# Transformer block with gated linear attention, product-key experts and latent attention

A Trainium2 kernel in Tile, and a series of changes to it. Each change is traced through the code, then its result is given.

The kernel processes 512 tokens of width 1024, in four blocks of 128, plus 256 context tokens; projection operands are split into `hi` and `lo` float32r parts so that three matmuls stand for one float32 product. After gated linear attention and neighbourhood attention comes an expert layer. Its first `NDENSE` = 3 blocks take a dense path: `s_part` computes Gelu scores for each of 128 groups `e`, the first `NSP` results are spilled to the DRAM tile `sd`, one-hot matmuls build the selection weights in `gd`, and the dense loop multiplies the two into `W` and accumulates `v_part` in six PSUM banks `po`. The fourth block takes `gather`: GpSimd fetches expert rows by indirect DMA and the vector engine accumulates them into `acc`, paced by `run_gather` between the selection and dense steps. Tile assigns the slots and inserts the waits, `tc.issue_after` adds order edges on an engine, and two further attention branches and gated output projections follow on `h2T`, made from the residual `xt`.

## The inputs

The reference program's inputs, by name, type and shape:

~~~text
x: float32 [1, 512, 1024]
c: float32 [1, 1024]
ctx: float32 [1, 256, 1024]
c_ctx: float32 [1024]
w_mod: float32 [1, 1024, 6144]
b_mod: float32 [1, 6144]
norm1: float32 [1, 1024]
norm2: float32 [1, 1024]
w_in: float32 [1, 1024, 4096]
w_out: float32 [1, 1024, 1024]
na_rpb: float32 [1, 8, 15, 31]
hg_lb: float32 [2, 2, 512]
hg_norm: float32 [1, 512]
peer_wq: float32 [1, 1024, 2048]
peer_keys: float32 [1, 8, 2, 128, 128]
peer_u: float32 [1, 16384, 1024]
peer_v: float32 [1, 16384, 1024]
norm_f: float32 [1024]
c_2: float32 [1, 1024]
positions_2: int32 [1, 512]
w_ada_2: float32 [1, 1024, 3072]
b_ada_2: float32 [1, 3072]
norm_gain_2: float32 [1, 1024]
w_in_2: float32 [1, 1024, 5280]
q_norm_gain_2: float32 [1, 384]
w_uq_2: float32 [1, 384, 768]
kv_norm_gain_2: float32 [1, 256]
w_ukv_2: float32 [1, 256, 1024]
w_branch_a_2: float32 [1, 512, 1024]
w_branch_b_2: float32 [1, 512, 1024]
w_out_2: float32 [1, 1024, 1024]
final_norm_gain_2: float32 [1024]
~~~

## The kernel

This version passes the check below. Parts that the changes do not touch are left out, as marked.

~~~python
import math
from contextlib import ExitStack
import numpy as np
import concourse.bass as bass
import concourse.tile as tile
from concourse import mybir
from concourse.masks import make_identity
F32 = mybir.dt.float32
I32 = mybir.dt.int32
U32 = mybir.dt.uint32
AF = mybir.ActivationFunctionType
OP = mybir.AluOpType
AX = mybir.AxisListType
PSUM = bass.MemoryType.PSUM
P = 128
T = 512
L = 256
TC = T + L
D = 1024
KT = D // P
NB = T // P
EPS = 1e-6
NEG = -1e30
GW = 256
NA_W = ((0, 2), (0, 3), (1, 3), (2, 2))
def _cols(w, width=GW):
    k, n = w.shape
    return w.reshape(k // P, P, n // width, width).transpose(2, 1, 0, 3).reshape(n // width, P, (k // P) * width)
def _pcol(v):
    v = v.reshape(-1, v.shape[-1])
    return v.reshape(v.shape[0], -1, P).transpose(2, 0, 1).reshape(P, -1)
# ... lines 32 to 52 left out
def layout(i):
# ... lines 54 to 93 left out
    rope[64:, 0] = np.tile(inv, 4)
    rope[64:, 1] = np.tile(np.concatenate([-np.ones(16), np.ones(16)]), 2)
# ... lines 96 to 104 left out
    f["smask"] = np.concatenate([t >= s, t < s], axis=1).astype(np.float32)
    return {k: np.ascontiguousarray(v) for k, v in f.items()}
F32R = mybir.dt.float32r
DRAM = bass.MemoryType.DRAM
BF16 = mybir.dt.bfloat16
NDENSE = 3
NS = 6
NSP = 88
PRE = 52
GEN = 3
GR = 1
G0 = 4
G1 = G0 + GR * 4 * NDENSE
BORDER = (3, 0, 1, 2)
NLIST = 8
HOLD = (34, 44, 51)
LAST = 4
MOD_ORDER = (0, 5, 1, 6, 2, 7, 3, 4)
EARLY = 3
NAB = 3
def program(tc, a, out, tap=None):
    nc = tc.nc
    V, S, G, PE, DMA = nc.vector, nc.scalar, nc.gpsimd, nc.tensor, nc.sync
    top = ExitStack()
    def pool(es, name, bufs=1, space=None, side=None):
        kw = dict(name=name, bufs=bufs)
        if space is not None:
            kw["space"] = space
        if side is not None:
            kw["side"] = side
        if space is not DRAM:
            kw["reuse_waits"] = "tile"
        return es.enter_context(tc.tile_pool(**kw))
    def raw(t, off, dims):
        return bass.AP(tensor=t.tensor, offset=t.offset + off, ap=[t.ap[0]] + [list(d) for d in dims])
    def dbg(name, t):
        if tap is not None and name in tap:
            DMA.dma_start(tap[name], t)
# ... lines 143 to 145 left out
    ident = cp.tile([P, P], F32, name="ident")
    make_identity(nc, ident)
    ones = cp.tile([P, 2], F32, name="ones")
    V.memset(ones, 1.0)
    mhalf = cp.tile([P, 1], F32, name="mhalf")
    V.memset(mhalf, -0.5)
    vecs = cp.tile([P, 125], F32, name="vecs")
    n1T, ng2T, bmT, baT, qgT, kgT, lbT, n2T, nfT = (
        vecs[:, x:y] for x, y in ((0, 8), (8, 16), (16, 64), (64, 88), (88, 91), (91, 93), (93, 109), (109, 117), (117, 125)))
    cs = cp.tile([P, KT, 3], F32, name="cs")
# ... lines 156 to 158 left out
    def mm(ps, lhs, rhs, first=True, last=True):
        last_mm[0] = PE.matmul(ps, lhs, rhs, start=first, stop=last)
    class Split:
        def __init__(self, hi, lo):
            self.hi, self.lo = hi, lo
    class Chunks:
        def __init__(self, n):
            self.t = [None] * n
        def __getitem__(self, ix):
            return self.t[ix[1]][:, ix[2]]
    def split(src, hi, lo, ehi=None, elo=None):
        (ehi or S.copy)(hi, src)
        (elo or V.tensor_tensor)(lo, src, hi.bitcast(F32), op=OP.subtract)
    def wload(name, j, k=KT):
        his, los = [], []
        for k0 in range(0, k, 4):
            n = min(4, k - k0)
            r = wpool["w"].tile([P, 4, GW], F32, name="wr")[:, :n, :]
            DMA.dma_start(r.rearrange("p k n -> p (k n)"), a[name][j][:, k0 * GW:(k0 + n) * GW])
            hi = wpool["w"].tile([P, 4, GW], F32R, name="wh")[:, :n, :]
            lo = wpool["w"].tile([P, 4, GW], F32R, name="wl")[:, :n, :]
            split(r, hi, lo)
            his += [hi[:, i, :] for i in range(n)]
            los += [lo[:, i, :] for i in range(n)]
        return Split(his, los)
    def proj_T(ps, w, m0, m, x, n0, n, k=KT):
        ms, ns = slice(m0, m0 + m), slice(n0, n0 + n)
        for kt in range(k):
            mm(ps[:m, :n], w.hi[kt][:, ms], x.hi[:, kt, ns], kt == 0, False)
            mm(ps[:m, :n], w.hi[kt][:, ms], x.lo[:, kt, ns], False, False)
            mm(ps[:m, :n], w.lo[kt][:, ms], x.hi[:, kt, ns], False, kt == k - 1)
    def proj_N(ps, x, t0, w, n=GW, k=KT):
        ts = slice(t0, t0 + P)
        for kt in range(k):
            mm(ps[:, :n], x.hi[:, kt, ts], w.hi[kt][:, :n], kt == 0, False)
            mm(ps[:, :n], x.hi[:, kt, ts], w.lo[kt][:, :n], False, False)
            mm(ps[:, :n], x.lo[:, kt, ts], w.hi[kt][:, :n], False, kt == k - 1)
    def rsqrt_mean(dst, ss, n):
        w = ss.shape[-1]
        V.tensor_scalar(dst, ss, 1.0 / n, EPS, op0=OP.mult, op1=OP.add)
        G.tensor_tensor(dst, dst, mhalf.to_broadcast([P, w]), op=OP.pow)
    def rstd_of(src, scr):
        ss = sm.tile([P, 1], F32, name="ss")
        S.activation(scr, src, AF.Square, accum_out=ss)
        r = sm.tile([P, 1], F32, name="rstd")
        rsqrt_mean(r, ss, D)
        return r
    cvec = cp.tile([P, 3 * KT + 32], F32, name="cvec")
# ... lines 207 to 211 left out
    pick = cp.tile([P, 32], F32, name="pick")
    V.reduce_sum(pick, ident.rearrange("p (g c) -> p c g", g=4), axis=AX.X)
    modT = cp.tile([P, 9, KT], F32, name="modT")
    def gemv_rows(ps, w, k0):
        for i in range(4):
            mm(ps[32 * i:32 * i + 32, :], cvec[:, 3 * (k0 + i):3 * (k0 + i) + 32], w[:, i, :], k0 == 0, k0 == 4)
    def gemv_T(pl, ps_pool, wname, part, v, slot, bias, tag="pm", share=False):
        for h2 in range(2):
            ps = ps_pool.tile([P, 512], F32, name=tag)
            for h in range(2):
                hf = 2 * h2 + h
                for k0 in (0, 4):
                    w = wpool["w"].tile([P, 4, GW], F32, name="wr") if share else pl.tile([P, 4, GW], F32, name="wg", bufs=2)
                    DMA.dma_start(w.rearrange("p k n -> p (k n)"), a[wname][4 * part + hf][:, k0 * GW:(k0 + 4) * GW])
                    gemv_rows(ps[:, h * GW:(h + 1) * GW], w, k0)
            row = pl.tile([P, 512], F32, name="row", bufs=1)
            S.copy(row, ps)
            ps = ps_pool.tile([P, 512], F32, name=tag)[:, :KT].rearrange("p (k o) -> p k o", o=2)
# ... lines 230 to 232 left out
    def bcast(ps_pool, dst, colT):
        for hf in range(2):
            ps = ps_pool.tile([P, 512], F32, name="pm")
            for k in range(4):
                mm(ps[:, k * P:(k + 1) * P], colT[:, 4 * hf + k:4 * hf + k + 1].to_broadcast([P, P]), ident)
            S.copy(dst[:, hf * 512:(hf + 1) * 512], ps)
    def to_hT(srcs, x, off, A_, B_, tp, stg):
        n = len(srcs) * P
        for kt in range(KT):
            ps = tp.tile([P, 512], F32, name="tp")
            for j, s_ in enumerate(srcs):
                PE.transpose(ps[:, j * P:(j + 1) * P], s_[:, kt * P:(kt + 1) * P], ident)
            t = stg.tile([P, 512], F32, name="hf", bufs=2)
            S.activation(t[:, :n], ps[:, :n], AF.Identity, bias=B_[:, kt:kt + 1], scale=A_[:, kt:kt + 1])
            split(t[:, :n], x.hi[:, kt, off:off + n], x.lo[:, kt, off:off + n], V.tensor_copy, V.tensor_tensor)
    eY = ExitStack()
    yp = pool(eY, "yT", side="right")
    yT = yp.tile([P, KT, T], F32, name="yT")
    class Turns:
        def __init__(self, *pools):
            self.pools, self.n = pools, 0
        def tile(self, *args, **kw):
            self.n += 1
            return self.pools[self.n % len(self.pools)].tile(*args, **kw)
# ... lines 257 to 263 left out
    hT = Split(hp.tile([P, KT, TC], F32R, name="hTh"), hp.tile([P, KT, TC], F32R, name="hTl"))
    with ExitStack() as es:
# ... lines 266 to 268 left out
        mrow = st.tile([P, 2 * D], F32, name="mrow", bufs=1)
        for i, j in enumerate(MOD_ORDER):
            if 1 <= i <= NB:
                t = st.tile([P, D], F32, name="xin", bufs=4)
                DMA.dma_start(t, a["x"][(i - 1) * P:i * P, :])
                xs.append(t)
            ps = pg.tile([P, 512], F32, name=f"pg{i % 2}")
            for k0 in (0, 4):
                w = st.tile([P, 4, GW], F32, name="wm", bufs=6)
# ... lines 278 to 280 left out
        for b in range(2):
            t = st.tile([P, D], F32, name="cin", bufs=2)
            DMA.dma_start(t, a["ctx"][b * P:(b + 1) * P, :])
            xs.append(t)
        pt = pg.tile([P, 2 * KT, 2], F32, name="pt")
        for j in range(2 * KT):
            mm(pt[:, j, :], mrow[:, j * P:(j + 1) * P], pick[:, 0:2])
        mx = [cp.tile([P, 2 * KT], F32, name=f"mx{v}") for v in range(2)]
# ... lines 289 to 291 left out
        for t in xs:
            scr = st.tile([P, D], F32, name="scr", bufs=2)
# ... lines 294 to 297 left out
    cosT = cp.tile([P, T], F32, name="cosT")
    with ExitStack() as eh:
        st = pool(eh, "ropes", 1)
        po32 = st.tile([P, T], I32, name="po32")
        DMA.dma_start(po32[64:P], a["pos"].to_broadcast([64, T]))
        rp = st.tile([P, 2], F32, name="rp")
        DMA.dma_start(rp, a["rope"])
        ang = st.tile([P, T], F32, name="ang")
# ... lines 306 to 309 left out
        PIB = 3.1415925
        for lo_, hi_, sh in ((96, P, 0.0), (64, 96, 0.25)):
            nf = st.tile([P, T], F32, name="nf")[lo_:hi_]
            ni = st.tile([P, T], I32, name="ni")[lo_:hi_]
# ... lines 314 to 329 left out
    kT = kvp.tile([P, 4, TC], F32, name="kT")
    vp = kvp.tile([P, 6, 512], F32, name="vp")
    lb0 = cp.tile([P, 8], F32, name="lb0")
    lb1 = cp.tile([P, 8], F32, name="lb1")
    z0, z1 = lbT[:, 0:8], lbT[:, 8:16]
    lm = sm.tile([P, 8], F32, name="lbm")
# ... lines 336 to 344 left out
    with ExitStack() as es:
        gp = pool(es, "gla")
        g2 = pool(es, "gla2", 2)
        lev = gp.tile([P, 7, P], I32, name="lev")
# ... lines 349 to 351 left out
        for p in range(2):
            Fs = [g2.tile([P, 2, TC], F32, name="F") for _ in range(2)]
            for d in range(2):
                w = wload("w_in", 8 + 2 * d + p)
                for h in range(2):
                    F_ = Fs[h]
                    for n0, n in ((0, T), (T, L)):
                        ps = pm.tile([P, 512], F32, name="pm")
# ... lines 360 to 365 left out
            for h in range(2):
                ps = pm.tile([P, 512], F32, name="pm")
                proj_T(ps, w, h * P, P, hT, 0, T)
                Qr = g2.tile([P, T], F32, name="Qr")
# ... lines 370 to 372 left out
            vn = gp.tile([P, 6, GW], F32, name="vn")
            w = wload("w_in", 12 + p)
            for t in range(6):
                ps = pm.tile([P, 512], F32, name="pm")
                proj_N(ps, hT, t * P, w)
                S.copy(vn[:, t, :], ps[:, :GW])
            hgnB = gp.tile([P, GW], F32, name="hgnB")
            DMA.dma_start(hgnB, a["hgn"][:, p * GW:(p + 1) * GW].to_broadcast([P, GW]))
            gs = gp.tile([P, NB, GW], F32, name="gs")
            w = wload("w_in", 14 + p)
            for t in range(NB):
                ps = pm.tile([P, 512], F32, name="pm")
# ... lines 385 to 388 left out
            for h in range(2):
                F_, Qr = Fs[h], Qrs[h]
                vh = vn[:, :, h * P:(h + 1) * P]
                K_ = g2.tile([P, 2, TC], F32, name="K")
                Q_ = g2.tile([P, 2, T], F32, name="Q")
# ... lines 394 to 396 left out
                A_ = g2.tile([P, NB, P], F32, name="A")
                K0 = g2.tile([P, T], F32, name="Kx")
                V.tensor_add(K0, K_[:, 0, :T], K_[:, 1, :T])
                ps = pA.tile([P, NB, P], F32, name="pA")
# ... lines 401 to 405 left out
                for k in range(7):
                    h_ = 1 << k
                    b2 = 2 * h_
                    Kx = g2.tile([P, T], F32, name="Kx")
# ... lines 410 to 413 left out
                    ps = pA.tile([P, NB, P], F32, name="pA")
# ... lines 415 to 423 left out
                    tn = gp.tile([P, 2, nt // 2], F32, name=f"tot{k}")
# ... lines 425 to 429 left out
                St = gp.tile([P, 2, NB, P], F32, name="St")
                for d in range(2):
                    chunks = [4, 5] + ([0, 1, 2] if d == 0 else [3, 2, 1])
                    kn = g2.tile([P, 5, P], F32, name="kn")
                    ps = pA.tile([P, NB, P], F32, name="pA")
                    ps2 = pA.tile([P, NB, P], F32, name="pA")
# ... lines 436 to 439 left out
                    ps = pA.tile([P, NB, P], F32, name="pA")
# ... lines 441 to 449 left out
                ss = sm.tile([P, NB], F32, name="hss")
                rs = sm.tile([P, NB], F32, name="hrs")
                scr = gp.tile([P, P], F32, name="hscr")
                po = pO.tile([P, NB, P], F32, name="pO")
# ... lines 454 to 461 left out
                yn = gp.tile([P, NB, P], F32, name="yn")
                for c in range(NB):
                    V.scalar_tensor_tensor(yn[:, c, :], po[:, c, :], rs[:, c:c + 1], gs[:, c, h * P:(h + 1) * P], op0=OP.mult, op1=OP.mult)
                ps = tp.tile([P, 512], F32, name="tp")
# ... lines 466 to 468 left out
    def vproj(j):
        w = wload("w_in", 4 + j)
        cs_ = slice(j * GW, (j + 1) * GW)
        for t in range(6):
            ps = pm.tile([P, 512], F32, name="pm")
# ... lines 474 to 477 left out
            vt = kvp.tile([P, GW], F32, name="vt", bufs=2)
# ... lines 479 to 483 left out
    def kproj(j):
        w = wload("w_in", 2 + j)
        for m in range(2):
            ps = pm.tile([P, 512], F32, name="pm")
            proj_T(ps, w, m * P, P, hT, 0, T)
            S.copy(kT[:, 2 * j + m, :T].rearrange("p (b r c) -> p b r c", r=8, c=16), ps.rearrange("p (r b c) -> p b r c", b=4, c=16))
            ps = pm.tile([P, 512], F32, name="pm")
            proj_T(ps, w, m * P, P, hT, T, L)
            S.copy(kT[:, 2 * j + m, T:], ps[:, :L])
# ... lines 493 to 496 left out
    with ExitStack() as es:
# ... lines 498 to 500 left out
        qT = np_.tile([P, 4, T], F32, name="qT")
        def qproj(j):
            w = wload("w_in", j)
            for m in range(2):
                ps = pm.tile([P, 512], F32, name="pm")
                proj_T(ps, w, m * P, P, hT, 0, T)
                S.mul(qT[:, 2 * j + m, :].rearrange("p (b r c) -> p b r c", r=8, c=16), ps.rearrange("p (r b c) -> p b r c", b=4, c=16), 0.125)
# ... lines 508 to 513 left out
        HH = [slice(0, 64), slice(64, P)]
        for hp2 in range(4):
            pv = pV.tile([P, 4, P], F32, name="pv")
            sums = n2.tile([P, 8], F32, name="sums")
            bts = []
            for hh in range(2):
                bt = n2.tile([P, 2304], F32, name="nab", bufs=NAB)
                DMA.dma_start(bt, a["nab"][2 * hp2 + hh])
                bts.append(bt)
            for qb in (0, 1, 3, 2):
# ... lines 524 to 527 left out
                pss = [pS.tile([P, 1024], F32, name="pS") for _ in range(2)]
# ... lines 529 to 532 left out
                for hh in range(2):
                    sc = n2.tile([P, 640], F32, name="sc", bufs=4)
                    mx_ = sm.tile([P, 1], F32, name="mx")
# ... lines 536 to 538 left out
                    pT = n2.tile([P, 5, P], F32, name="pT", bufs=4)
                    gw = 4 if nk == 2 else 3
                    for g0 in range(0, nk + 2, gw):
                        m = min(gw, nk + 2 - g0)
                        pt = tp.tile([P, 512], F32, name="tp")
# ... lines 544 to 554 left out
            rs_ = pm.tile([P, 512], F32, name="pm")
# ... lines 556 to 558 left out
            rn = n2.tile([P, T], F32, name="rn")
# ... lines 560 to 564 left out
            if hp2 < 3:
                part = 2 + hp2
                gemv_T(gv, pm, "w_mod", part, 0, part, bmT[:, part * 8:part * 8 + 8])
        V.scalar_tensor_tensor(modT[:, 4, :], modT[:, 4, :], 1.0, n2T, op0=OP.add, op1=OP.mult)
    dbg("yT", yT)
    eH.close()
    ND = NDENSE
    nd = ND * P
    dpx = pool(top, "dramx", 1, DRAM)
    x1d = dpx.tile([NB, P, D], F32, name="x1d")
    eWB = ExitStack()
    wpool["w"] = pool(eWB, "weightsM", 4)
    hq = pool(eWB, "hTB")
    h2T = Split(hq.tile([P, KT, T], F32R, name="h2h"), hq.tile([P, KT, T], F32R, name="h2l"))
    eM = ExitStack()
    dp = pool(eM, "dram", 1, DRAM)
    gd = dp.tile([32, P, ND * 4, P], F32, name="gd")
    sd = dp.tile([NSP, P, ND * P], F32, name="sd")
    mp = pool(eM, "mid")
    gt2T = modT[:, 5, :]
    h2g = {b: mp.tile([P, D], F32, name=f"h2_{b}") for b in range(ND, NB)}
    idx = {b: mp.tile([P, P], I32, name=f"idx{b}") for b in range(ND, NB)}
    gate = {b: mp.tile([P, P], F32, name=f"gate{b}") for b in range(ND, NB)}
    selT = [mp.tile([P, 3, P], F32, name=f"selT{b}") for b in range(ND)]
    ior = mp.tile([P, P], F32, name="ior")
    def h2_of(b, x):
        t = h2g[b] if b in h2g else st.tile([P, D], F32, name="h2t")
        r = rstd_of(x, t)
        V.scalar_tensor_tensor(t, x, r, A2, op0=OP.mult, op1=OP.mult)
        V.tensor_add(t, t, B2)
        c0 = b * P
        for g in range(2):
            ps = tp.tile([P, 512], F32, name="tp").rearrange("p (k c) -> p k c", k=4)
            for k in range(4):
                kt = 4 * g + k
                PE.transpose(ps[:, k, :], t[:, kt * P:(kt + 1) * P], ident)
            hi, lo = (x_[:, 4 * g:4 * g + 4, c0:c0 + P] for x_ in (h2T.hi, h2T.lo))
            S.copy(hi, ps)
            V.tensor_tensor(lo, ps, hi.bitcast(F32), op=OP.subtract)
    sbuf = pool(eM, "sbufS", NS)
    pS = pool(eM, "pS3", 2, PSUM)
    with ExitStack() as es:
# ... lines 607 to 609 left out
        A2 = st.tile([P, D], F32, name="A2", bufs=1)
        B2 = st.tile([P, D], F32, name="B2", bufs=1)
        yS = Split(st.tile([P, KT, T], F32R, name="yh", bufs=1), st.tile([P, KT, T], F32R, name="yl", bufs=1))
        gt1 = st.tile([P, D], F32, name="gt1", bufs=1)
        bcast(pm, gt1, modT[:, 2, :])
        xt = [st.tile([P, D], F32, name=f"x{b}", bufs=1) for b in range(NB)]
# ... lines 616 to 619 left out
        for j in range(4):
# ... lines 621 to 625 left out
            for b in range(NB):
                ps = pm.tile([P, 512], F32, name="pm")
                proj_N(ps, yS, b * P, w)
                t = st.tile([P, GW], F32, name="t1")
# ... lines 630 to 636 left out
    def s_part(e, elo=None):
        u_ = wpool["w"].tile([P, KT, P], F32, name="wr")
        DMA.dma_start(u_.rearrange("p a b -> p (a b)"), a["uT"][e])
        hi = wpool["w"].tile([P, KT, P], F32R, name="wh")
        lo = wpool["w"].tile([P, KT, P], F32R, name="wl")
        split(u_, hi, lo, S.copy, elo)
        ps = pS.tile([P, 512], F32, name="pS3")
        for kt in range(KT):
            mm(ps[:, :nd], hi[:, kt, :], h2T.hi[:, kt, :nd], kt == 0, False)
            mm(ps[:, :nd], hi[:, kt, :], h2T.lo[:, kt, :nd], False, False)
            mm(ps[:, :nd], lo[:, kt, :], h2T.hi[:, kt, :nd], False, kt == KT - 1)
        r = sbuf.tile([P, nd], F32, name="S")
        S.activation(r, ps[:, :nd], AF.Gelu)
        return r
# ... lines 651 to 653 left out
    nfB = ug.tile([P, D], F32, name="nfB")
    DMA.dma_start(nfB, a["rows"][0:1, :].to_broadcast([P, D]))
    S.activation(nfB, nfB, AF.Square)
    gt2 = ug.tile([P, D], F32, name="gt2")
    acc = {b: ug.tile([P, D], F32, name=f"pacc{b}") for b in range(ND, NB)}
    eU = ExitStack()
    up = pool(eU, "uv", 4)
    ux = pool(eU, "uvx", 1)
    dts = {b: ux.tile([P, P], F32, name=f"dts{b}") for b in range(ND, NB)}
    for b in acc:
        V.memset(acc[b], 0.0)
    GRP = 2
    def gather(b, j0):
        tl = []
        for j in range(j0, j0 + GRP):
            uv = up.tile([P, 2 * D], F32, name="uv")
            G.indirect_dma_start(out=uv, out_offset=None, in_=a["uv"], in_offset=bass.IndirectOffsetOnAxis(ap=idx[b][:, j:j + 1], axis=0))
            V.scalar_tensor_tensor(uv[:, :D], uv[:, :D], 1.0, h2g[b], op0=OP.mult, op1=OP.mult, accum_out=dts[b][:, j:j + 1])
            tl.append(uv)
        ds_ = dts[b][:, j0:j0 + GRP]
        S.activation(ds_, ds_, AF.Gelu)
        V.tensor_mul(ds_, ds_, gate[b][:, j0:j0 + GRP])
        for j in range(j0, j0 + GRP):
            V.scalar_tensor_tensor(acc[b], tl[j - j0][:, D:], dts[b][:, j:j + 1], acc[b], op0=OP.mult, op1=OP.add)
    todo = [(b, j0) for b in range(ND, NB) for j0 in range(0, P, GRP)]
    prog = [0]
    def run_gather(upto):
        for k in range(prog[0], min(upto, len(todo))):
            gather(*todo[k])
        prog[0] = max(prog[0], upto)
    eR = ExitStack()
    tp = pool(eR, "tp2", 1, PSUM)
    pm = pool(eR, "pm2", 4, PSUM)
    rb = pool(eR, "routeb")
    r2 = rb
    keysT = rb.tile([P, 16, P], F32, name="keysT")
    DMA.dma_start(keysT.rearrange("p a b -> p (a b)"), a["keysT"])
    ior32 = rb.tile([P, P], I32, name="ior32")
    G.iota(ior32, pattern=[[1, P]], base=0, channel_multiplier=0)
    V.tensor_copy(ior, ior32)
    iob = rb.tile([P, 16, 16], BF16, name="iob")
    V.tensor_copy(iob, ior[:, :16, None].to_broadcast([P, 16, 16]))
    zer = rb.tile([P, P], F32, name="zer")
    V.memset(zer, 0.0)
    def top16(src, w, val, pos):
        t = r2.tile([P, P], F32, name="mr", bufs=1)[:, :w]
        V.max(val[:, 0:8], src)
        V.max_index(pos[:, 0:8], val[:, 0:8], src)
        V.match_replace(t, val[:, 0:8], src, -3e38)
        V.max(val[:, 8:16], t)
        V.max_index(pos[:, 8:16], val[:, 8:16], t)
    REG = ((0, 1, 16, 0), (1, 3, 8, 16), (4, 4, 4, 40), (8, 8, 1, 56))
    svs = [rb.tile([P, 16, 16], F32, name=f"sv{b}") for b in range(NB)]
    sis = [rb.tile([P, 16, 16], U32, name=f"si{b}") for b in range(NB)]
    def routing(b):
        sv, si = svs[b], sis[b]
        sif = r2.tile([P, 8, 2, 16], BF16, name="sif")
        V.tensor_copy(sif.rearrange("p a b c -> p (a b) c"), si)
        cand = r2.tile([P, 8, 64], F32, name="cand")
# ... lines 713 to 717 left out
        tv = r2.tile([P, 8, 16], F32, name="tv")
        ti = r2.tile([P, 8, 16], U32, name="ti")
# ... lines 720 to 723 left out
        for lim in (16, 40, 56):
            m_ = rb.tile([P, P], U32, name=f"msk{lim}")
            V.tensor_scalar(m_, tp_, lim, None, op0=OP.is_ge)
            ms.append(m_)
        ab = r2.tile([P, 2, P], F32, name="ab")
        V.memset(ab[:, 0], 0.0)
        V.tensor_copy(ab[:, 1], tp_)
        for i, (sh, sub, msk) in enumerate(((3, 1.0, 7), (2, 6.0, 3))):
            u = rb.tile([P, P], U32, name="du")
            f_ = rb.tile([P, P], F32, name="df")
# ... lines 734 to 736 left out
            u = rb.tile([P, P], U32, name="du")
            f_ = rb.tile([P, P], F32, name="df")
# ... lines 739 to 741 left out
        f_ = rb.tile([P, P], F32, name="df")
# ... lines 743 to 745 left out
        abb = r2.tile([P, 2, 8, 16], BF16, name="abb")
        V.tensor_copy(abb.rearrange("p s h k -> p s (h k)"), ab)
        sel = []
        for s_ in range(2):
            eq = r2.tile([P, 8, 16, 16], BF16, name="eq", bufs=1)
            V.tensor_tensor(eq, abb[:, s_][:, :, None, :].to_broadcast([P, 8, 16, 16]), iob[:, None].to_broadcast([P, 8, 16, 16]), op=OP.is_equal)
            V.tensor_tensor(eq, eq, sif[:, :, s_, :][:, :, :, None].to_broadcast([P, 8, 16, 16]), op=OP.mult)
            for w in (8, 4, 2):
                V.tensor_tensor(eq[:, :, 0:w, :], eq[:, :, 0:w, :], eq[:, :, w:2 * w, :], op=OP.add)
            t = r2.tile([P, 8, 16], F32, name=f"sel{s_}")
            V.tensor_tensor(t, eq[:, :, 0, :], eq[:, :, 1, :], op=OP.add)
            sel.append(t.rearrange("p a b -> p (a b)"))
        tm = r2.tile([P, 8, 16], F32, name="tm")
        V.tensor_tensor(tm, tv, tv[:, :, 0:1].to_broadcast([P, 8, 16]), op=OP.subtract)
        S.activation(tm, tm, AF.Exp)
        ts_ = r2.tile([P, 8], F32, name="ts")
        V.reduce_sum(ts_, tm, axis=AX.X)
        V.reciprocal(ts_, ts_)
        gt_ = gate[b] if b in gate else r2.tile([P, P], F32, name="gt_")
        V.tensor_tensor(gt_.rearrange("p (h k) -> p h k", k=16), tm, ts_[:, :, None].to_broadcast([P, 8, 16]), op=OP.mult)
        if b in idx:
            V.scalar_tensor_tensor(sel[0], sel[0], 128.0, sel[1], op0=OP.mult, op1=OP.add)
            V.tensor_copy(idx[b], sel[0])
        else:
            ps = tp.tile([P, 512], F32, name="tp").rearrange("p (k c) -> p k c", k=4)
            with tc.issue_after(after[HOLD[b]].ins):
                for j, t in enumerate((sel[0], sel[1], gt_)):
                    PE.transpose(ps[:, j, :], t, ident)
            S.copy(selT[b], ps[:, :3, :])
    for j in range(8):
        qT = r2.tile([P, 2, T], F32, name="pqT", bufs=2)
        w = wload("wq", j)
        for m in range(2):
            ps = pm.tile([P, 512], F32, name="pm")
# ... lines 780 to 782 left out
        for i in BORDER:
            ps = pm.tile([P, 512], F32, name="pm")
            for m in range(2):
                mm(ps[:, m * P:(m + 1) * P], qT[:, m, i * P:(i + 1) * P], keysT[:, 2 * j + m, :])
            sc = r2.tile([P, 2, P], F32, name="rsc", bufs=NLIST)
# ... lines 788 to 807 left out
    with ExitStack() as es:
# ... lines 809 to 811 left out
        for b in range(ND):
            i1_, i2_, g_ = (selT[b][:, k, :] for k in range(3))
            for tg in range(4):
                for e in range(PRE + GEN * (4 * b + tg), PRE + GEN * (4 * b + tg + 1)):
                    DMA.dma_start(sd[e], s_part(e))
                stg = gg.tile([P, P, 32], F32, name="stg")
                for t8 in range(0, 32, 8):
                    ts = slice(tg * 32 + t8, tg * 32 + t8 + 8)
                    bc = lambda z: z[:, ts][:, :, None].to_broadcast([P, 8, P])
                    iob8 = ior[:, None, :].to_broadcast([P, 8, P])
                    Rh = oh.tile([P, 8, P], F32, name="Rh")
                    ri = V.tensor_tensor(Rh, iob8, bc(i1_), op=OP.is_equal)
                    Lq = oh.tile([P, 8, P], F32, name="Lq")
                    Lh = Lq
                    V.tensor_tensor(Lq, iob8, bc(i2_), op=OP.is_equal)
                    if t8 == 24:
                        V.tensor_tensor(Lh, Lq, bc(g_), op=OP.mult)
                    else:
                        for j in range(8):
                            S.activation(Lh[:, j, :], Lq[:, j, :], AF.Copy, scale=g_[:, tg * 32 + t8 + j:tg * 32 + t8 + j + 1])
                    for t4 in range(0, 8, 4):
                        ps = pG.tile([P, 4, P], F32, name="pG")
                        for j in range(4):
                            mm(ps[:, j, :], Lh[:, t4 + j, :], Rh[:, t4 + j, :])
                        S.copy(stg[:, :, t8 + t4:t8 + t4 + 4], ps.rearrange("p t i -> p i t"))
                with tc.issue_after(ri.ins):
                    run_gather(G0 + GR * (b * 4 + tg + 1))
                DMA.dma_start(gd[:, :, b * 4 + tg, :].rearrange("q p x -> p q x"), stg.rearrange("p (q i) t -> p q (i t)", i=4))
    Ss = {}
    order = []
    fresh = list(range(NSP, P))
    for e in range(0, NSP, 4):
        order += list(range(e, e + 4))
        k = (P - NSP) * (e + 4) // NSP // 4 * 4
        while NSP + k > fresh[0] if fresh else False:
            order.append(fresh.pop(0))
# ... lines 848 to 852 left out
    with ExitStack() as es:
        d2 = pool(eU, "dense2", 2)
        tail = []
        def v_part(bl, z):
            n, Wh, Wl, vh, vl = z
            for b in bl:
                bs = slice(b * P, (b + 1) * P)
                for hf in range(2):
                    hs = slice(hf * 512, (hf + 1) * 512)
                    mm(po[b, hf], Wh[:, bs], vh[:, hs], n == 0, False)
                    mm(po[b, hf], Wh[:, bs], vl[:, hs], False, False)
                    mm(po[b, hf], Wl[:, bs], vh[:, hs], False, n == P - 1)
        pO = pool(es, "pO3", 1, PSUM)
        po = {(b, hf): pO.tile([P, 512], F32, name=f"po{b}_{hf}") for b in range(ND) for hf in range(2)}
        Gt = None
        for n, e in enumerate(order):
            if e >= NSP and fresh:
                Ss[fresh[0]] = s_part(fresh[0], V.tensor_tensor)
                fresh.pop(0)
            if e < NSP:
                Ss[e] = d2.tile([P, nd], F32, name="Sr")
                DMA.dma_start(Ss[e], sd[e])
            if e % 4 == 0:
                Gt = d2.tile([P, ND * 4, 4, 32], F32, name="Gt")
                DMA.dma_start(Gt.rearrange("p a b c -> p (a b c)"), gd[e // 4].rearrange("p a b -> p (a b)"))
            v_ = wpool["w"].tile([P, D], F32, name="wr")
            DMA.dma_start(v_, a["uv"][e * P:(e + 1) * P, D:])
            vh = wpool["w"].tile([P, D], F32R, name="wh")
            vl = wpool["w"].tile([P, D], F32R, name="wl")
            split(v_, vh, vl)
            W = d2.tile([P, nd], F32, name="W")
            Sv = Ss.pop(e)
            wi = V.tensor_mul(W.rearrange("p (a c) -> p a c", c=32), Sv.rearrange("p (a c) -> p a c", c=32), Gt[:, :, e % 4, :])
            Wh = d2.tile([P, nd], F32R, name="Wh", bufs=LAST)
            Wl = d2.tile([P, nd], F32R, name="Wl", bufs=LAST)
            split(W, Wh, Wl, S.copy, V.tensor_tensor)
            tail.append((n, Wh, Wl, vh, vl))
            if n < P - LAST:
                v_part(range(ND), tail.pop())
            with tc.issue_after(wi.ins):
                run_gather(G1 + (len(todo) - G1) * (n + 1) // (P - 10))
            if n == 40:
                for hf in range(2):
                    ps = pS.tile([P, 512], F32, name="pS3")
                    for k in range(4):
                        mm(ps[:, k * P:(k + 1) * P], gt2T[:, 4 * hf + k:4 * hf + k + 1].to_broadcast([P, P]), ident)
                    S.copy(gt2[:, hf * 512:(hf + 1) * 512], ps)
        for b in range(ND):
            for z in tail:
                v_part((b,), z)
        eU.close()
        xp = pool(top, "x", side="right")
        uf = pool(es, "uvf")
        xt = [xp.tile([P, D], F32, name=f"x{b}") for b in range(NB)]
        rr = xp.tile([P, NB, 2], F32, name="rr")
        for b in list(range(ND, NB)) + list(range(ND)):
            DMA.dma_start(xt[b], x1d[b])
            t = uf.tile([P, D], F32, name="fin", bufs=2)
            if b < ND:
                for hf in range(2):
                    sl = slice(hf * 512, (hf + 1) * 512)
                    V.tensor_mul(t[:, sl], po[b, hf], gt2[:, sl])
            else:
                V.tensor_mul(t, acc[b], gt2)
            V.tensor_add(xt[b], xt[b], t)
            ss = uf.tile([P, 2], F32, name="ss2", bufs=2)
            sq = uf.tile([P, D], F32, name="xsq", bufs=1)
            S.activation(sq, xt[b], AF.Square, accum_out=ss[:, 0:1])
            V.scalar_tensor_tensor(sq, sq, 1.0, nfB, op0=OP.mult, op1=OP.mult, accum_out=ss[:, 1:2])
            V.tensor_scalar(ss, ss, 1.0 / D, None, op0=OP.mult)
            V.tensor_scalar(ss[:, 0:1], ss[:, 0:1], EPS, None, op0=OP.add)
            V.scalar_tensor_tensor(ss[:, 1:2], ss[:, 0:1], EPS, ss[:, 1:2], op0=OP.mult, op1=OP.add)
            G.tensor_tensor(rr[:, b, :], ss, mhalf.to_broadcast([P, 2]), op=OP.pow)
            t = uf.tile([P, D], F32, name="xs3", bufs=2)
            V.tensor_scalar_mul(t, xt[b], rr[:, b, 1:2])
            for g in range(2):
                ps = pS.tile([P, 512], F32, name="pS3").rearrange("p (k c) -> p k c", k=4)
                hf = uf.tile([P, 4, P], F32, name="hf", bufs=2)
                for k in range(4):
                    kt = 4 * g + k
                    PE.transpose(ps[:, k, :], t[:, kt * P:(kt + 1) * P], ident)
                    S.activation(hf[:, k, :], ps[:, k, :], AF.Identity, bias=modT[:, 6, kt:kt + 1], scale=modT[:, 7, kt:kt + 1])
                hi, lo = (x_[:, 4 * g:4 * g + 4, b * P:(b + 1) * P] for x_ in (h2T.hi, h2T.lo))
                split(hf, hi, lo, V.tensor_copy, V.tensor_tensor)
    eM.close()
    with ExitStack() as es:
        bp = pool(es, "b2")
        hT = h2T
        smask = bp.tile([P, 2, P], F32, name="smask")
        DMA.dma_start(smask.rearrange("p a b -> p (a b)"), a["smask"])
        cmask = bp.tile([P, T], F32, name="cmask")
        DMA.dma_start(cmask, a["cmask"])
        oa = Split(bp.tile([P, 4, T], F32R, name="oah"), Chunks(4))
        obp = pool(es, "ob", side="right")
        ob = Split(obp.tile([P, 4, T], F32R, name="obh"), Chunks(4))
        eL = ExitStack()
        lp = pool(eL, "lat", side="right")
        cq = Split(lp.tile([P, 3, T], F32R, name="cqh"), Chunks(3))
        ck = Split(lp.tile([P, 2, T], F32R, name="ckh"), Chunks(2))
        kpe = lp.tile([P, T], F32, name="kpe")
# ... lines 953 to 956 left out
        def silu_proj(pool_, wname, j0):
            res = []
            for j in range(2):
                w = wload(wname, j0 + j)
                for m in range(2):
                    ps = pm.tile([P, 512], F32, name="pm")
                    proj_T(ps, w, m * P, P, hT, 0, T)
                    z = pool_.tile([P, T], F32, name="z", bufs=5)
                    S.activation(z, ps, AF.Sigmoid)
                    V.tensor_mul(z, z, ps)
                    res.append(z)
            return res
        def gate_out(pv, z, pool_, o, c):
            V.tensor_mul(z, pv.rearrange("p a b -> p (a b)"), z)
            o.lo.t[c] = pool_.tile([P, T], F32R, name="z", bufs=5)
            split(z, o.hi[:, c, :], o.lo.t[c], S.copy, V.tensor_tensor)
        def finish(pool_, prs, qb, pv, vt, hp2):
            pTs = []
            nkt = qb + 1
            for hh in range(2):
                pT = pool_.tile([P, 4, P], F32, name="pT", bufs=2)
                pt = tp.tile([P, 512], F32, name="tp")
# ... lines 979 to 987 left out
        def rope_into(dst, ps):
            t = lp.tile([P, T], F32, name="ropet")
            V.tensor_mul(dst[64:96], ps[64:96], cosT[64:96])
            V.tensor_mul(t[64:96], ps[96:P], cosT[96:P])
            V.tensor_add(dst[64:96], dst[64:96], t[64:96])
        with ExitStack() as eB:
            sp = pool(eB, "sb")
            qT = sp.tile([P, 4, T], F32, name="bqT")
            kT = sp.tile([P, 4, T], F32, name="bkT")
            vn = sp.tile([P, 4, 512], F32, name="bvn")
            zero = sp.tile([P, 1], F32, name="zero")
            V.memset(zero, 0.0)
            for j in range(2):
                w = wload("w_sb", 4 + j)
                for t in list(range(ND, NB)) + list(range(ND)):
                    ps = pm.tile([P, 512], F32, name="pm")
                    proj_N(ps, hT, t * P, w)
                    S.copy(vn[:, t, j * GW:(j + 1) * GW], ps[:, :GW])
            for j in (0, 2, 1, 3):
                w = wload("w_sb", j)
                for m in range(2):
                    ps = pm.tile([P, 512], F32, name="pm")
# ... lines 1010 to 1016 left out
            for hp2 in range(4):
                pv = pV.tile([P, 4, P], F32, name="pv")
                for qb in range(NB):
                    n = (qb + 1) * P
                    pss = [pS.tile([P, 512], F32, name="pS") for _ in range(2)]
# ... lines 1022 to 1024 left out
                    for ps in pss:
                        be = bb.tile([P, T], F32, name="be")
                        om = bb.tile([P, T + 8], F32, name="om")
# ... lines 1028 to 1038 left out
        for j in reversed(range(3)):
            w = wload("w_lat", j)
            for m in range(2):
                ps = pm.tile([P, 512], F32, name="pm")
                proj_T(ps, w, m * P, P, hT, 0, T)
                if 2 * j + m < 5:
                    t = lp.tile([P, T], F32, name="cr", bufs=6)
# ... lines 1046 to 1049 left out
        for c0, n, gain, dst in ((3, 2, kgT, ck), (0, 3, qgT, cq)):
            ps = pS.tile([P, 512], F32, name="pS")
            for c in range(n):
                sq = lp.tile([P, T], F32, name="ropet")
# ... lines 1054 to 1056 left out
            ssq = lp.tile([P, 8], F32, name="ssq")
# ... lines 1058 to 1060 left out
            rc = lp.tile([P, 8], F32, name="rc")
            rsqrt_mean(rc, ssq, n * P)
            rb_ = pS.tile([P, 512], F32, name="pS")
            for b in range(NB):
                mm(rb_[:, b * P:(b + 1) * P], rc[:, 2 * b:2 * b + 1].to_broadcast([P, P]), ident)
            for c in range(n):
                t = cr[c0 + c]
                V.scalar_tensor_tensor(t, t, gain[:, c:c + 1], rb_, op0=OP.mult, op1=OP.mult)
                dst.lo.t[c] = lp.tile([P, T], F32R, name="cr", bufs=6)
                split(t, dst.hi[:, c, :], dst.lo.t[c], S.copy, V.tensor_tensor)
        zb = silu_proj(obp, "w_gate", 0)
        with ExitStack() as en:
            nf2 = pool(en, "nf").tile([P, D], F32, name="nf2")
            DMA.dma_start(nf2, a["rows"][0:1, :].to_broadcast([P, D]))
            for b in range(NB):
                V.scalar_tensor_tensor(xt[b], xt[b], rr[:, b, 0:1], nf2, op0=OP.mult, op1=OP.mult)
        eM2 = ExitStack()
        ml = pool(eM2, "mla")
        qm = ml.tile([P, 8, T], F32, name="qm")
        km = ml.tile([P, 8, T], F32, name="km")
        vm = ml.tile([P, 4, 512], F32, name="vm")
        for j in range(2):
            w = wload("w_uk", j, 2)
            for m in range(2):
                h = 4 * j + 2 * m
                ps = pm.tile([P, 512], F32, name="pm")
# ... lines 1087 to 1090 left out
        for j in range(4):
            w = wload("w_uq", j, 3)
            for m in range(2):
                h = 2 * j + m
                ps = pm.tile([P, 512], F32, name="pm")
# ... lines 1096 to 1098 left out
        for j in range(2):
            w = wload("w_uv", j, 2)
            for t in range(NB):
                ps = pm.tile([P, 512], F32, name="pm")
# ... lines 1103 to 1106 left out
        ga = gap_.tile([P, KT, T], F32, name="ga")
        with ExitStack() as em:
            mb = pool(em, "mlab", 3)
            SC = 1.0 / math.sqrt(96)
            for hp2 in range(4):
                pv = pV.tile([P, 4, P], F32, name="pv")
                for qb in range(NB):
                    n = (qb + 1) * P
                    prs = []
                    for hh in range(2):
                        h = 2 * hp2 + hh
                        ps = pS.tile([P, 512], F32, name="pS")
                        mm(ps[:, :n], qm[0:96, h, qb * P:(qb + 1) * P], km[0:96, h, :n])
                        pr = mb.tile([P, T], F32, name="pr")
                        mx_ = sm.tile([P, 1], F32, name="mx")
                        V.tensor_tensor_reduce(out=pr[:, :n], in0=ps[:, :n], in1=cmask[:, T - n:], scale=1.0, scalar=NEG, op0=OP.add, op1=OP.max, accum_out=mx_)
                        V.tensor_scalar_mul(mx_, mx_, -SC)
                        sum_ = sm.tile([P, 1], F32, name="sum")
# ... lines 1125 to 1131 left out
        for j in range(4):
            w = wload("w_gate", 2 + j)
            for m in range(2):
                ps = pm.tile([P, 512], F32, name="pm")
                proj_T(ps, w, m * P, P, hT, 0, T)
                S.copy(ga[:, 2 * j + m, :], ps)
        with ExitStack() as ef:
            fp = pool(ef, "fin", 2)
            gateB = fp.tile([P, D], F32, name="gateB", bufs=1)
            bcast(pm, gateB, modT[:, 8, :])
            mg = Split(fp.tile([P, KT, T], F32R, name="mgh", bufs=1), fp.tile([P, KT, T], F32R, name="mgl", bufs=1))
            for j in range(4):
                wg = wload("w_gate", 6 + j)
                gb = []
                for m in range(2):
                    c = 2 * j + m
                    ps = pm.tile([P, 512], F32, name="pm")
                    proj_T(ps, wg, m * P, P, hT, 0, T)
                    g = fp.tile([P, T], F32, name="gb")
# ... lines 1151 to 1153 left out
                for wn, o, gs in (("w_a", oa, [ga[:, 2 * j, :], ga[:, 2 * j + 1, :]]), ("w_b", ob, gb)):
                    wy = wload(wn, j, 4)
                    for m in range(2):
                        ps = pm.tile([P, 512], F32, name="pm")
# ... lines 1158 to 1163 left out
            fnB = fp.tile([P, D], F32, name="fnB", bufs=1)
            DMA.dma_start(fnB, a["rows"][1:2, :].to_broadcast([P, D]))
            def o2(b, j, w):
                ps = pm.tile([P, 512], F32, name="pm")
                proj_N(ps, mg, b * P, w)
                t = fp.tile([P, GW], F32, name="t1")
                sl = slice(j * GW, (j + 1) * GW)
                V.tensor_mul(t, ps[:, :GW], gateB[:, sl])
                V.tensor_add(xt[b][:, sl], xt[b][:, sl], t)
# ... lines 1173 to 1177 left out
            for b in range(NB):
                o2(b, 3, w)
                scr = fp.tile([P, D], F32, name="fscr", bufs=1)
# ... lines 1181 to 1185 left out
def kernel(**inputs):
# ... lines 1187 to 1191 left out
    for name, arr in host.items():
        arrays[f"in_{name}_dram"] = arr
        args[name] = nc.dram_tensor(f"in_{name}_dram", arr.shape, mybir.dt.from_np(arr.dtype), kind="ExternalInput").ap()
    out = nc.dram_tensor("out_0_dram", (T, D), F32, kind="ExternalOutput").ap()
# ... lines 1196 to 1200 left out
~~~

## The check

Each version is built for the chip and then run in the instruction-level simulator with its race detector on. The run must end, and the outputs must be finite and agree with the reference within bounds. A version can fail by a data race (a PSUM bank conflict among them), a semaphore race, a deadlock, NaN or inf, wrong values, a read of memory that it has not written, or a refusal by the build. The simulator fills memory that was never written with NaN and refuses most reads of bytes that still belong to an earlier tile. Tile gives a tile its slot at its first write; tiles of one tag take their slots in the order in which the code first writes them, while other ready work may be reordered; a deadlock over slots is found when the kernel is built.

## Change 1, to the kernel above

~~~diff
--- before.py
+++ after.py
@@ -114,9 +114,10 @@
 GEN = 3
 GR = 1
 G0 = 4
-G1 = G0 + GR * 4 * NDENSE
+G1 = G0 + 11
 BORDER = (3, 0, 1, 2)
 NLIST = 8
+XG = 32
 HOLD = (34, 44, 51)
 LAST = 4
 MOD_ORDER = (0, 5, 1, 6, 2, 7, 3, 4)
@@ -569,7 +570,9 @@
     dbg("yT", yT)
     eH.close()
     ND = NDENSE
-    nd = ND * P
+    nd = ND * P - XG
+    NTG = nd // 32
+    XS = P // XG
     dpx = pool(top, "dramx", 1, DRAM)
     x1d = dpx.tile([NB, P, D], F32, name="x1d")
     eWB = ExitStack()
@@ -578,20 +581,27 @@
     h2T = Split(hq.tile([P, KT, T], F32R, name="h2h"), hq.tile([P, KT, T], F32R, name="h2l"))
     eM = ExitStack()
     dp = pool(eM, "dram", 1, DRAM)
-    gd = dp.tile([32, P, ND * 4, P], F32, name="gd")
-    sd = dp.tile([NSP, P, ND * P], F32, name="sd")
+    gd = dp.tile([32, P, NTG, P], F32, name="gd")
+    sd = dp.tile([NSP, P, nd], F32, name="sd")
     mp = pool(eM, "mid")
     gt2T = modT[:, 5, :]
-    h2g = {b: mp.tile([P, D], F32, name=f"h2_{b}") for b in range(ND, NB)}
-    idx = {b: mp.tile([P, P], I32, name=f"idx{b}") for b in range(ND, NB)}
-    gate = {b: mp.tile([P, P], F32, name=f"gate{b}") for b in range(ND, NB)}
+    XB = ND - 1
+    r0 = P - XG
+    ncol = {b: P for b in range(ND, NB)}
+    ncol[XB] = XG
+    h2g = {b: mp.tile([P, D], F32, name=f"h2_{b}") for b in ncol}
+    idx = {b: mp.tile([P, n], I32, name=f"idx{b}") for b, n in ncol.items()}
+    gate = {b: mp.tile([P, n], F32, name=f"gate{b}") for b, n in ncol.items()}
     selT = [mp.tile([P, 3, P], F32, name=f"selT{b}") for b in range(ND)]
     ior = mp.tile([P, P], F32, name="ior")
     def h2_of(b, x):
-        t = h2g[b] if b in h2g else st.tile([P, D], F32, name="h2t")
+        t = h2g[b] if b >= ND else st.tile([P, D], F32, name="h2t")
         r = rstd_of(x, t)
         V.scalar_tensor_tensor(t, x, r, A2, op0=OP.mult, op1=OP.mult)
         V.tensor_add(t, t, B2)
+        if b == XB:
+            for g in range(XS):
+                DMA.dma_start(h2g[b][g * XG:(g + 1) * XG, :], t[r0:P, :])
         c0 = b * P
         for g in range(2):
             ps = tp.tile([P, 512], F32, name="tp").rearrange("p (k c) -> p k c", k=4)
@@ -659,7 +669,8 @@
     eU = ExitStack()
     up = pool(eU, "uv", 4)
     ux = pool(eU, "uvx", 1)
-    dts = {b: ux.tile([P, P], F32, name=f"dts{b}") for b in range(ND, NB)}
+    acc[XB] = ux.tile([P, D], F32, name="paccx")
+    dts = {b: ux.tile([P, n], F32, name=f"dts{b}") for b, n in ncol.items()}
     for b in acc:
         V.memset(acc[b], 0.0)
     GRP = 2
@@ -675,7 +686,7 @@
         V.tensor_mul(ds_, ds_, gate[b][:, j0:j0 + GRP])
         for j in range(j0, j0 + GRP):
             V.scalar_tensor_tensor(acc[b], tl[j - j0][:, D:], dts[b][:, j:j + 1], acc[b], op0=OP.mult, op1=OP.add)
-    todo = [(b, j0) for b in range(ND, NB) for j0 in range(0, P, GRP)]
+    todo = [(b, j0) for b, n in ncol.items() for j0 in range(0, n, GRP)]
     prog = [0]
     def run_gather(upto):
         for k in range(prog[0], min(upto, len(todo))):
@@ -761,9 +772,17 @@
         ts_ = r2.tile([P, 8], F32, name="ts")
         V.reduce_sum(ts_, tm, axis=AX.X)
         V.reciprocal(ts_, ts_)
-        gt_ = gate[b] if b in gate else r2.tile([P, P], F32, name="gt_")
+        gt_ = gate[b] if b >= ND else r2.tile([P, P], F32, name="gt_")
         V.tensor_tensor(gt_.rearrange("p (h k) -> p h k", k=16), tm, ts_[:, :, None].to_broadcast([P, 8, 16]), op=OP.mult)
-        if b in idx:
+        if b == XB:
+            xf = r2.tile([P, P], F32, name="xf")
+            xi = r2.tile([P, P], I32, name="xi")
+            V.scalar_tensor_tensor(xf[r0:P], sel[0][r0:P], 128.0, sel[1][r0:P], op0=OP.mult, op1=OP.add)
+            V.tensor_copy(xi[r0:P], xf[r0:P])
+            for g in range(XS):
+                DMA.dma_start(idx[b][g * XG:(g + 1) * XG, :], xi[r0:P, g * XG:(g + 1) * XG])
+                DMA.dma_start(gate[b][g * XG:(g + 1) * XG, :], gt_[r0:P, g * XG:(g + 1) * XG])
+        if b >= ND:
             V.scalar_tensor_tensor(sel[0], sel[0], 128.0, sel[1], op0=OP.mult, op1=OP.add)
             V.tensor_copy(idx[b], sel[0])
         else:
@@ -811,7 +830,7 @@
         pG = pool(es, "pG", 4, PSUM)
         for b in range(ND):
             i1_, i2_, g_ = (selT[b][:, k, :] for k in range(3))
-            for tg in range(4):
+            for tg in range(min(4, NTG - 4 * b)):
                 for e in range(PRE + GEN * (4 * b + tg), PRE + GEN * (4 * b + tg + 1)):
                     DMA.dma_start(sd[e], s_part(e))
                 stg = gg.tile([P, P, 32], F32, name="stg")
@@ -873,18 +892,19 @@
                 Ss[e] = d2.tile([P, nd], F32, name="Sr")
                 DMA.dma_start(Ss[e], sd[e])
             if e % 4 == 0:
-                Gt = d2.tile([P, ND * 4, 4, 32], F32, name="Gt")
+                Gt = d2.tile([P, NTG, 4, 32], F32, name="Gt")
                 DMA.dma_start(Gt.rearrange("p a b c -> p (a b c)"), gd[e // 4].rearrange("p a b -> p (a b)"))
             v_ = wpool["w"].tile([P, D], F32, name="wr")
             DMA.dma_start(v_, a["uv"][e * P:(e + 1) * P, D:])
             vh = wpool["w"].tile([P, D], F32R, name="wh")
             vl = wpool["w"].tile([P, D], F32R, name="wl")
             split(v_, vh, vl)
-            W = d2.tile([P, nd], F32, name="W")
+            W = d2.tile([P, ND * P], F32, name="W")
+            G.memset(W[:, nd:], 0.0)
             Sv = Ss.pop(e)
-            wi = V.tensor_mul(W.rearrange("p (a c) -> p a c", c=32), Sv.rearrange("p (a c) -> p a c", c=32), Gt[:, :, e % 4, :])
-            Wh = d2.tile([P, nd], F32R, name="Wh", bufs=LAST)
-            Wl = d2.tile([P, nd], F32R, name="Wl", bufs=LAST)
+            wi = V.tensor_mul(W[:, :nd].rearrange("p (a c) -> p a c", c=32), Sv.rearrange("p (a c) -> p a c", c=32), Gt[:, :, e % 4, :])
+            Wh = d2.tile([P, ND * P], F32R, name="Wh", bufs=LAST)
+            Wl = d2.tile([P, ND * P], F32R, name="Wl", bufs=LAST)
             split(W, Wh, Wl, S.copy, V.tensor_tensor)
             tail.append((n, Wh, Wl, vh, vl))
             if n < P - LAST:
@@ -898,6 +918,9 @@
                         mm(ps[:, k * P:(k + 1) * P], gt2T[:, 4 * hf + k:4 * hf + k + 1].to_broadcast([P, P]), ident)
                     S.copy(gt2[:, hf * 512:(hf + 1) * 512], ps)
         for b in range(ND):
+            if b == XB:
+                for hf in range(2):
+                    mm(po[b, hf][r0:P, :], pick[:, :XG], acc[b][:, hf * 512:(hf + 1) * 512], False, False)
             for z in tail:
                 v_part((b,), z)
         eU.close()
~~~

The change narrows the dense part to 352 tokens and sends block XB's last 32 tokens through the gather path, folded over four partition groups and added into po by a matmul. Two things are to be checked: whether every sd[e] with e below NSP is written before Sr loads it, and whether the added mm puts each token's four partial sums into its own row of po.

`sd` has `NSP` = 88 planes. The selection loop stores planes with `DMA.dma_start(sd[e], s_part(e))`, three per step, starting at `PRE + GEN * (4 * b + tg)`. With `nd` = 352, `NTG` is 11, and `range(min(4, NTG - 4 * b))` gives 4, 4 and 3 trips. The step number `4 * b + tg` therefore ends at 10, and e runs from 52 to 52 + 33 - 1 = 84. The twelfth step, which carried planes 85, 86 and 87 and made 52 + 3 * 12 equal 88, no longer exists.

The dense loop still tests `if e < NSP:` against 88. When `order` reaches e = 85, `DMA.dma_start(Ss[e], sd[e])` reads a whole plane of 128 x 352 floats whose store has gone. The simulator holds NaN there, and 86 and 87 are the same.

The added `mm` is in order. `pick[p, c]` is 1 where p mod 32 equals c, so row 96 + c of `po` receives partitions c, 32 + c, 64 + c and 96 + c of `acc[XB]`. It stands after the dense loop, so the load of `sd[85]` is met first.

Verdict: it produces NaN or inf.

Result: the version produced NaN or inf.

~~~text
NonfiniteError: sd_4190 has 45056 nan elements, 100%
~~~

## Change 2, to the kernel above

~~~diff
--- before.py
+++ after.py
@@ -835,7 +835,7 @@
                             mm(ps[:, j, :], Lh[:, t4 + j, :], Rh[:, t4 + j, :])
                         S.copy(stg[:, :, t8 + t4:t8 + t4 + 4], ps.rearrange("p t i -> p i t"))
                 with tc.issue_after(ri.ins):
-                    run_gather(G0 + GR * (b * 4 + tg + 1))
+                    run_gather(GR * (b * 4 + tg + 1))
                 DMA.dma_start(gd[:, :, b * 4 + tg, :].rearrange("q p x -> p q x"), stg.rearrange("p (q i) t -> p q (i t)", i=4))
     Ss = {}
     order = []
@@ -890,7 +890,7 @@
             if n < P - LAST:
                 v_part(range(ND), tail.pop())
             with tc.issue_after(wi.ins):
-                run_gather(G1 + (len(todo) - G1) * (n + 1) // (P - 10))
+                run_gather(GR * ND * 4 - (GR * ND * 4 - len(todo)) * (n + 1) // P)
             if n == 40:
                 for hf in range(2):
                     ps = pS.tile([P, 512], F32, name="pS3")
~~~

The change drops the G0 offset from run_gather's targets in the selection loop and respaces the dense loop's targets over all P steps, with a negated floor division. Two things are to be checked: whether the target reaches len(todo) by the last n, so that acc is complete when read, and whether targets at or below prog[0] neither skip nor repeat a gather.

`todo` covers block 3 only, with j0 from 0 to 126 in steps of 2, so it has 64 entries. In the dense loop `GR * ND * 4` is 12, and the product is divided before the subtraction: 12 - (-52 * (n + 1) // 128). Floor division of a negative number rounds down, so the target is 12 plus 52 * (n + 1) / 128 rounded up. It is 13 at n = 0, 63 at n = 124 and 64 at n = 125, and it stays 64 through n = 127. All gathers are thus emitted by the end of the loop, before `V.tensor_mul(t, acc[b], gt2)`, and Tile orders that read after the writes of `acc[b]`.

`run_gather` iterates `range(prog[0], min(upto, len(todo)))` and then stores `max(prog[0], upto)`. A target at or below `prog[0]` gives an empty range and leaves `prog[0]` alone; a larger one starts exactly at the first entry not yet emitted. The selection targets 1 to 12 and the dense targets 13 to 64 never fall, so each of the 64 entries is emitted once, whatever `prog[0]` was on entry.

Verdict: it passes the check.

Result: the version passed the check.

## Change 3, to the kernel above

~~~diff
--- before.py
+++ after.py
@@ -904,7 +904,6 @@
         xp = pool(top, "x", side="right")
         uf = pool(es, "uvf")
         xt = [xp.tile([P, D], F32, name=f"x{b}") for b in range(NB)]
-        rr = xp.tile([P, NB, 2], F32, name="rr")
         for b in list(range(ND, NB)) + list(range(ND)):
             DMA.dma_start(xt[b], x1d[b])
             t = uf.tile([P, D], F32, name="fin", bufs=2)
@@ -915,16 +914,12 @@
             else:
                 V.tensor_mul(t, acc[b], gt2)
             V.tensor_add(xt[b], xt[b], t)
-            ss = uf.tile([P, 2], F32, name="ss2", bufs=2)
-            sq = uf.tile([P, D], F32, name="xsq", bufs=1)
-            S.activation(sq, xt[b], AF.Square, accum_out=ss[:, 0:1])
-            V.scalar_tensor_tensor(sq, sq, 1.0, nfB, op0=OP.mult, op1=OP.mult, accum_out=ss[:, 1:2])
-            V.tensor_scalar(ss, ss, 1.0 / D, None, op0=OP.mult)
-            V.tensor_scalar(ss[:, 0:1], ss[:, 0:1], EPS, None, op0=OP.add)
-            V.scalar_tensor_tensor(ss[:, 1:2], ss[:, 0:1], EPS, ss[:, 1:2], op0=OP.mult, op1=OP.add)
-            G.tensor_tensor(rr[:, b, :], ss, mhalf.to_broadcast([P, 2]), op=OP.pow)
+            r = rstd_of(xt[b], t)
+            V.scalar_tensor_tensor(xt[b], xt[b], r, nfB, op0=OP.mult, op1=OP.mult)
+            dbg(f"x2_{b}", xt[b])
             t = uf.tile([P, D], F32, name="xs3", bufs=2)
-            V.tensor_scalar_mul(t, xt[b], rr[:, b, 1:2])
+            r = rstd_of(xt[b], t)
+            V.tensor_scalar_mul(t, xt[b], r)
             for g in range(2):
                 ps = pS.tile([P, 512], F32, name="pS3").rearrange("p (k c) -> p k c", k=4)
                 hf = uf.tile([P, 4, P], F32, name="hf", bufs=2)
@@ -1069,11 +1064,6 @@
                 dst.lo.t[c] = lp.tile([P, T], F32R, name="cr", bufs=6)
                 split(t, dst.hi[:, c, :], dst.lo.t[c], S.copy, V.tensor_tensor)
         zb = silu_proj(obp, "w_gate", 0)
-        with ExitStack() as en:
-            nf2 = pool(en, "nf").tile([P, D], F32, name="nf2")
-            DMA.dma_start(nf2, a["rows"][0:1, :].to_broadcast([P, D]))
-            for b in range(NB):
-                V.scalar_tensor_tensor(xt[b], xt[b], rr[:, b, 0:1], nf2, op0=OP.mult, op1=OP.mult)
         eM2 = ExitStack()
         ml = pool(eM2, "mla")
         qm = ml.tile([P, 8, T], F32, name="qm")
~~~

The change replaces the combined statistics in rr with two successive rstd_of calls, scales xt[b] by its norm and nfB at once, and deletes the later nf2 pass. Two things are to be checked: whether t, passed to rstd_of as scratch, has no value still needed when it is overwritten, and whether nfB holds the gain itself when it multiplies xt[b].

The first `t` is the `fin` tile. `V.tensor_add(xt[b], xt[b], t)` reads it, and only then does `rstd_of(xt[b], t)` overwrite it with squares; Tile orders that write after the read. The second `t` is a new `xs3` tile, filled by `rstd_of` as scratch and then fully rewritten by `V.tensor_scalar_mul(t, xt[b], r)`. No needed value is lost.

`nfB` is loaded from `a["rows"][0:1, :]`, and the line after the load is `S.activation(nfB, nfB, AF.Square)`. It therefore holds the squared gain, which the removed statistics needed for a mean of squares. The gain itself came from `nf2`, a fresh load of the same row. The new `V.scalar_tensor_tensor(xt[b], xt[b], r, nfB, ...)` scales the residual by the square, which also drops the sign of a negative gain. `o2` adds its projections onto this `xt[b]`, so the output carries the error.

A second fault follows it. The kernel's old `t` was `xt[b]` times a scalar, so the gain must have reached `h2T` through `scale=modT[:, 7, kt:kt + 1]`; now that scale acts on values already multiplied by `nfB`. The multiplication by `nfB` comes first.

Verdict: it gives wrong values.

Result: the version gave wrong values.

~~~text
output 0 (1, 512, 1024): relative error 6.257e-01 (under 2e-2 is asked for); farthest at (0, 225, 902): -16.234651565551758 for 14.665907859802246
~~~
